# A change to a kernel

A Trainium2 kernel in Tile. Each change is traced through the code before it is run; then its result is given, and at the end why.

## The inputs

From the reference program:

~~~python
D_MODEL = 1024
BATCH = 1
SEQ = 256
DEPTH = 1
N_MEM = 256
EPS = 1e-6
GLA_HEADS = 4
GLA_DK = D_MODEL // 16
GLA_DV = D_MODEL // 8
GLA_RANK = 16
GLA_GATE_NORMALIZER = 16.0
GLA_CHUNK = 64
MOBA_HEADS = 4
MOBA_DH = D_MODEL // 16
MOBA_BLOCK = 256
MOBA_TOPK = 3
MOBA_QBLOCK = 128
MEM_HEADS = 4
MEM_DH = D_MODEL // 16
GLA_QK_W = GLA_HEADS * GLA_DK
GLA_V_W = GLA_HEADS * GLA_DV
MOBA_W = MOBA_HEADS * MOBA_DH
MEM_W = MEM_HEADS * MEM_DH
D_MIX = GLA_V_W + MOBA_W + MEM_W
IN_SPLITS = (GLA_QK_W, GLA_QK_W, GLA_V_W, GLA_V_W, GLA_RANK, MOBA_W, MOBA_W, MOBA_W, MEM_W)
D_IN = sum(IN_SPLITS)
N_GROUPS = 4
EXPERTS_PER_GROUP = 8
N_EXPERTS = N_GROUPS * EXPERTS_PER_GROUP
MOE_TOPK = 2
MOE_FF = D_MODEL // 2
MOE_BLOCK = 128
kernel_name = 'hymba_gla_moba_mem_hmoe_layer'
_drawn_inputs = setup_inputs
def setup_inputs(seed: int = 0) -> dict:
    key = jax.random.key(seed)
    ks = jax.random.split(key, 24)
    L = DEPTH
    def nrm(k, shape, fan_in):
        return jax.random.normal(k, shape, jnp.float32) * fan_in ** -0.5
    def gain(k, shape):
        return 1.0 + 0.02 * jax.random.normal(k, shape, jnp.float32)
    return {
        'x': jax.random.normal(ks[0], (BATCH, SEQ, D_MODEL), jnp.float32),
        'mem': jax.random.normal(ks[1], (BATCH, N_MEM, D_MODEL), jnp.float32),
        'attn_norm_g': gain(ks[2], (L, D_MODEL)),
        'mem_norm_g': gain(ks[3], (L, D_MODEL)),
        'w_in': nrm(ks[4], (L, D_MODEL, D_IN), D_MODEL),
        'w_gla_gk': nrm(ks[5], (L, GLA_RANK, GLA_QK_W), GLA_RANK),
        'b_gla_gk': 0.1 * jax.random.normal(ks[6], (L, GLA_QK_W), jnp.float32),
        'gla_out_norm_g': gain(ks[7], (L, GLA_DV)),
        'moba_q_norm_g': gain(ks[8], (L, MOBA_DH)),
        'moba_k_norm_g': gain(ks[9], (L, MOBA_DH)),
        'w_mem_kv': nrm(ks[10], (L, D_MODEL, 2 * MEM_W), D_MODEL),
        'mem_q_norm_g': gain(ks[11], (L, MEM_DH)),
        'mem_k_norm_g': gain(ks[12], (L, MEM_DH)),
        'w_out': nrm(ks[13], (L, D_MIX, D_MODEL), D_MIX),
        'ffn_norm_g': gain(ks[14], (L, D_MODEL)),
        'w_router_group': nrm(ks[15], (L, D_MODEL, N_GROUPS), D_MODEL),
        'b_router_group': 0.01 * jax.random.normal(ks[16], (L, N_GROUPS), jnp.float32),
        'w_router_expert': nrm(ks[17], (L, N_GROUPS, D_MODEL, EXPERTS_PER_GROUP), D_MODEL),
        'b_router_expert': 0.01 * jax.random.normal(ks[18], (L, N_GROUPS, EXPERTS_PER_GROUP), jnp.float32),
        'w_gate': nrm(ks[19], (L, N_EXPERTS, D_MODEL, MOE_FF), D_MODEL),
        'w_up': nrm(ks[20], (L, N_EXPERTS, D_MODEL, MOE_FF), D_MODEL),
        'w_down': nrm(ks[21], (L, N_EXPERTS, MOE_FF, D_MODEL), MOE_FF),
    }
def setup_inputs(seed=0):
    import zlib
    import numpy as np
    out = dict(_drawn_inputs(seed))
    spreads = {}
    factors = {'mem_norm_g': 8.0,
     'gla_out_norm_g': 25.131,
     'moba_q_norm_g': 29.929,
     'moba_k_norm_g': 29.432,
     'mem_q_norm_g': 8.0,
     'mem_k_norm_g': 8.0,
     'b_router_group': 62.178,
     'b_router_expert': 25.006,
     'b_gla_gk': 2.903,
     'ffn_norm_g': 8.0}
    for name, (base, spread) in spreads.items():
        noise = np.random.default_rng([zlib.crc32(name.encode()), seed]).standard_normal(out[name].shape)
        drawn = base * np.exp(spread * noise) if base else spread * noise
        out[name] = jnp.asarray(drawn.astype(out[name].dtype))
    for name, factor in factors.items():
        out[name] = (out[name] * factor).astype(out[name].dtype)
    return out
~~~

## The kernel

This version passes the check below. Parts that the changes do not touch are left out, as marked.

~~~python
from contextlib import ExitStack
import numpy as np
import concourse.bass as bass
import concourse.tile as tile
from concourse import mybir
from concourse.masks import make_identity
F32 = mybir.dt.float32
F32R = mybir.dt.float32r
BF16 = mybir.dt.bfloat16
I32 = mybir.dt.int32
U32 = mybir.dt.uint32
AF = mybir.ActivationFunctionType
# ... lines 13 to 15 left out
P = 128
T = 256
NT = T // P
D = 1024
KD = D // P
FF = 512
KF = FF // P
NE = 32
# ... lines 24 to 26 left out
NBLK = 16
EPS = 1e-6
BIG = 1e30
RING = 17
W4 = 4
LATE = 3
H4 = 4
SLOPES = [2.0 ** (-8.0 * (h + 1) / H4) for h in range(H4)]
def layer(tc, x, mem, attn_norm_g, mem_norm_g, w_in, w_gla_gk, b_gla_gk, gla_out_norm_g,
          moba_q_norm_g, moba_k_norm_g, w_mem_kv, mem_q_norm_g, mem_k_norm_g, w_out,
          ffn_norm_g, w_router_group, b_router_group, w_router_expert, b_router_expert,
          w_gate, w_up, w_down, out):
    nc = tc.nc
    with ExitStack() as ctx:
        const = ctx.enter_context(tc.tile_pool(name="const", bufs=1))
        keep = ctx.enter_context(tc.tile_pool(name="keep", bufs=1))
        oh_pool = ctx.enter_context(tc.tile_pool(name="oh", bufs=2))
        ring = ctx.enter_context(tc.tile_pool(name="ring", bufs=RING))
        psum = ctx.enter_context(tc.tile_pool(name="psum", bufs=1, space=PSUM))
        fctx = ctx.enter_context(ExitStack())
        stage = fctx.enter_context(tc.tile_pool(name="stage", bufs=2))
        work = fctx.enter_context(tc.tile_pool(name="work", bufs=4))
        small = fctx.enter_context(tc.tile_pool(name="small", bufs=2))
        load = nc.sync.dma_start
        def bank(tag, name):
            return psum.tile([P, 512], F32, tag=tag, name=name, bufs=4 if tag == "mm" else 2)
        def slot(name, dtype=F32):
            return ring.tile([P, 2048], dtype, tag="chunk", name=name)
        def chunk(src, name, shape, v=None):
            v = slot(name) if v is None else v
            if len(shape) == 2:
                v = v.rearrange("p (a b) -> p a b", a=shape[0])
            else:
                v = v.rearrange("p (a b c) -> p a b c", a=shape[0], b=shape[1])
            load(out=v, in_=src)
            return v
        def load_rows(src, t, name):
# ... lines 64 to 73 stand in the diff
        nc.gpsimd.memset(mhalf, -0.5)
        hT = [slot(f"hT{n}", F32R).rearrange("p (a b) -> p a b", a=KD) for n in range(2)]
# ... lines 76 to 122 stand in the diff
        posm = keep.tile([P, NT, NE], F32, name="posm")
        gates = keep.tile([P, NT, NE], F32, name="gates")
        blk_pos = keep.tile([P, NT, NBLK], F32, name="blk_pos")
        blk_gate = keep.tile([P, NT, NBLK], F32, name="blk_gate")
        blk_e = keep.tile([P, NBLK], F32, name="blk_e")
        blk_n = keep.tile([P, 1], I32, name="blk_n")
        cur = keep.tile([P, 1], F32, name="cur")
        tot = keep.tile([P, NE], F32, name="tot")
        dec = keep.tile([P, 8], F32, name="dec")
        def batch_onehot(b):
            oh = oh_pool.tile([P, NT, EB, C], F32, name=f"oh{b}", tag="oh")
            nc.vector.tensor_tensor(oh, iota_s.unsqueeze(1).unsqueeze(1).to_broadcast([P, NT, EB, C]),
                                    posm[:, :, EB * b:EB * b + EB].unsqueeze(3).to_broadcast([P, NT, EB, C]),
                                    op=ALU.is_equal)
            return oh
        def rstd_of(ss, n, width, name):
            ms = small.tile([P, n], F32, name="ms_" + name, tag="ms")
            nc.vector.tensor_scalar(ms, ss, 1.0 / width, EPS, op0=ALU.mult, op1=ALU.add)
            r = small.tile([P, n], F32, name="rs_" + name, tag="rs")
            nc.gpsimd.tensor_tensor(r, ms, mhalf[:, 0:n], op=ALU.pow)
            return r
        def split(src, hi, lo):
            nc.scalar.copy(hi, src)
            nc.vector.tensor_tensor(lo, src, hi.bitcast(F32), op=ALU.subtract)
        PASSES = ((0, 0), (0, 1), (1, 0))
        def split_w(src, name):
            n = src.shape[1]
# ... lines 150 to 192 stand in the diff
                                compare_op=ALU.is_ge, fill=0)
        nc.gpsimd.memset(amask[0:64, 64:128], 0)
        ltri = const.tile([P, P], BF16, name="ltri")
        nc.gpsimd.memset(ltri, 1.0)
        nc.gpsimd.affine_select(out=ltri, in_=ltri, pattern=[[1, P]], base=-1, channel_multiplier=-1,
# ... lines 198 to 260 stand in the diff
            qn = work.tile([P, 512], F32, name="qn_" + name, tag="w2")[:, 0:64 * n]
            nc.scalar.activation(qn, ps, AF.Square)
            ss = small.tile([P, n], F32, name="ss_" + name, tag="ss")
            nc.vector.tensor_reduce(ss, qn.rearrange("p (a b) -> p a b", b=64), axis=AX.X, op=ALU.add)
            r = rstd_of(ss, n, 64, name)
            nc.vector.tensor_tensor(qn.rearrange("p (a b) -> p a b", b=64), ps.rearrange("p (a b) -> p a b", b=64),
                                    r.unsqueeze(2).to_broadcast([P, n, 64]), op=ALU.mult)
            return qn
        def heads_T(qns, n, g0, dst, name):
            for t, qn in enumerate(qns):
                pt = bank("tr", f"ptn_{name}{t}").rearrange("p (a b) -> p a b", a=4)
                for j in range(n // 2):
                    nc.tensor.transpose(pt[:, j], qn[:, P * j:P * j + P], ident)
                a = n // 4
                nc.vector.tensor_tensor(dst[:, :, P * t:P * t + P].rearrange("p (a b) c -> p a b c", a=a),
                                        pt[:, 0:n // 2].rearrange("p (a b) c -> p a b c", a=a),
                                        graw[:, g0:g0 + a].unsqueeze(2).unsqueeze(3).to_broadcast([P, a, 2, P]),
                                        op=ALU.mult)
# ... lines 279 to 342 stand in the diff
            else:
                for par in range(2):
                    nc.vector.tensor_reduce(nm[:, par:4:2], sc[par], axis=AX.X, op=ALU.max, negate=True)
                srcs = [sc[h % 2][:, h // 2] for h in range(H4)]
            nc.vector.tensor_scalar(nm, nm, 0.125, None, op0=ALU.mult)
            for h in range(H4):
                nc.scalar.activation(pe[:, h, 0:n], srcs[h], AF.Exp, bias=nm[:, h:h + 1], scale=0.125,
                                     accum_out=den[:, h:h + 1])
            rd = small.tile([P, 4], F32, name="rd_" + name, tag="rd")
            nc.vector.reciprocal(rd, den)
            for h in range(H4):
                nc.vector.tensor_scalar(pe[:, h, 0:n], pe[:, h, 0:n], rd[:, h:h + 1], None, op0=ALU.mult)
            for jb in range(n // P):
                pt = bank("tr", f"ptp_{name}{jb}").rearrange("p (a b) -> p a b", a=4)
                for h in range(H4):
                    nc.tensor.transpose(pt[:, h], pe[:, h, P * jb:P * jb + P], ident)
                nc.scalar.copy(pT[:, jb, :, P * t:P * t + P], pt)
        def scores(qT, kT, t, n, name):
            ps = [bank("at", f"ps_{name}{par}").rearrange("p (a b) -> p a b", a=2)[:, :, 0:n] for par in range(2)]
            for pr in range(2):
                for par in range(2):
                    s = slice(64 * par, 64 * par + 64)
                    nc.tensor.matmul(ps[par][:, pr], qT[s, pr, P * t:P * t + P], kT[s, pr, 0:n], start=True, stop=True)
            return ps
        def pv(vals, pT, causal, k0, name):
            for pr in range(2):
                po = bank("at", f"po_{name}{pr}")[:, 0:T]
                for jb in range(NT):
                    j0 = P * jb if causal else 0
                    for par in range(2):
                        h = 2 * pr + par
                        d = slice(64 * par, 64 * par + 64)
                        nc.tensor.matmul(po[d, j0:T], vals[:, jb, 64 * h:64 * h + 64], pT[:, jb, h, j0:T],
                                         start=(jb == 0), stop=(jb == 1), skip_group_check=True)
                split(po, mix[1][:, 0, k0 + pr], mix[1][:, 1, k0 + pr])
        mbP = keep.tile([P, NT, H4, T], F32, name="mbP", tag="xn")
# ... lines 379 to 390 stand in the diff
            po = bank("mm", f"po_g{t}")
            for h in range(H4):
                nc.tensor.matmul(po[:, P * h:P * h + P], aT[h % 2][:, 2 * t + h // 2], vg[:, t, P * h:P * h + P],
                                 start=(h == 0), stop=False, skip_group_check=True)
            for pr in range(2):
                for cc in range(2):
                    c = 2 * t + cc
                    if c > 0:
                        nc.tensor.matmul(po[64 * cc:64 * cc + 64, 256 * pr:256 * pr + 256],
                                         qd[:, pr, 64 * c:64 * c + 64], st[c][:, pr], start=False, stop=True,
                                         skip_group_check=True)
            po_g.append(po)
        on = [sg1[:, 512 + 512 * t:1024 + 512 * t] for t in range(NT)]
        for t in range(NT):
            sq = work.tile([P, 512], F32, name=f"sq_g{t}", tag="w2")
            nc.scalar.activation(sq, po_g[t], AF.Square)
            ss = small.tile([P, 4], F32, name=f"ss_g{t}", tag="ss")
            nc.vector.tensor_reduce(ss, sq.rearrange("p (a b) -> p a b", b=P), axis=AX.X, op=ALU.add)
            r = rstd_of(ss, 4, P, f"g{t}")
# ... lines 410 to 416 stand in the diff
            softmax_T(scores(mqT, mkT, t, T, f"mm{t}"), T, None, mmP, t, f"mm{t}")
        for t, ps in enumerate(proj(w_r, hT, "p_r")):
            rs = work.tile([P, 512], F32, name=f"rs{t}", tag="w2")
            nc.scalar.activation(rs, ps, AF.Silu)
            nc.vector.tensor_tensor(on[t], on[t], rs, op=ALU.mult)
            pt = bank("tr", f"pt_g{t}").rearrange("p (a b) -> p a b", a=4)
            for h in range(H4):
                nc.tensor.transpose(pt[:, h], on[t][:, P * h:P * h + P], ident)
            tg = work.tile([P, 4, P], F32, name=f"tg_g{t}", tag="w2")
            nc.scalar.activation(tg, pt, AF.Copy, scale=gno)
# ... lines 427 to 433 stand in the diff
            wp = split_w(w_o[(k // 2 + 2) % 4][:, k % 2:k % 2 + 1], name)
            for t in ts:
                for half in range(2):
                    for n, (a, b) in enumerate(PASSES):
                        nc.tensor.matmul(po[t][half], mix[k // 4][:, a, k % 4, P * t:P * t + P],
                                         wp[b][:, 0, 512 * half:512 * half + 512],
# ... lines 440 to 456 stand in the diff
            xT = stage.tile([P, KD, P], F32, name=f"xT{t}", tag="hi")
# ... lines 458 to 470 stand in the diff
            return v.to_broadcast([P, NT, n])
        iota_e2, iota_g2 = (v.unsqueeze(1).to_broadcast([P, NT, NE]) for v in (iota_e, iota_g))
        gm = sm_tile([P, NT, 8], "gm")
        gi = sm_tile([P, NT, 8], "gi", U32)
        for t in range(NT):
            nc.vector.max(gm[:, t], lg[:, t, 0:8])
            nc.vector.max_index(gi[:, t], gm[:, t], lg[:, t, 0:8])
# ... lines 478 to 482 left out
        nc.vector.scalar_tensor_tensor(le, pen, -BIG, lg[:, :, 8:40], op0=ALU.mult, op1=ALU.add)
# ... lines 484 to 494 left out
        nc.vector.tensor_tensor(s1, iota_e2, wide(ef[:, :, 1:2], NE), op=ALU.is_equal)
        nc.vector.tensor_tensor(sel, s0, s1, op=ALU.add)
        pp = bank("at", "pp")
        nc.tensor.matmul(pp[:, 0:32], ltri, sel[:, 0], start=True, stop=True)
        nc.tensor.matmul(pp[:, 32:64], ones, sel[:, 0], start=True, stop=False)
        nc.tensor.matmul(pp[:, 32:64], ltri, sel[:, 1], start=False, stop=True)
        nc.vector.scalar_tensor_tensor(posm, pp[:, 0:64].rearrange("p (a b) -> p a b", a=NT), 1.0, sel,
# ... lines 502 to 508 stand in the diff
        den = sm_tile([P, NT], "dng")
        ex4 = sm_tile([P, NT, 4], "ex4")
        exl = sm_tile([P, NT, NE], "exl")
        for t in range(NT):
            nc.scalar.activation(ex4[:, t], lg[:, t, 0:4], AF.Exp, bias=ng[:, t, 0:1], accum_out=den[:, t:t + 1])
            nc.scalar.activation(exl[:, t], le[:, t], AF.Exp, bias=ng[:, t, 1:2])
        nc.vector.tensor_tensor(exl, exl, sel, op=ALU.mult)
        den2 = sm_tile([P, NT], "den2")
        nc.vector.tensor_reduce(den2, exl, axis=AX.X, op=ALU.add)
        nc.vector.tensor_tensor(den2, den2, den, op=ALU.mult)
        nc.vector.reciprocal(den, den2)
        nc.vector.tensor_tensor(gates, exl, wide(den.unsqueeze(2), NE), op=ALU.mult)
        pt = bank("at", "ptot")
        nc.tensor.matmul(pt[:, 0:32], ones, sel[:, 0], start=True, stop=False)
# ... lines 523 to 530 stand in the diff
        def gather(oh, name):
            xg = ex.tile([P, KD, P], F32, name="xg_" + name, tag="xg", bufs=1)
            pgs = [bank("tr", f"pg_{name}{q}").rearrange("p (a b) -> p a b", a=4) for q in range(2)]
            for t in range(NT):
                for q in range(2):
                    for j in range(4):
                        nc.tensor.matmul(pgs[q][:, j], xn[:, t, 4 * q + j], oh[:, t], start=(t == 0 and j == 0),
                                         stop=(t == NT - 1), skip_group_check=True)
            for q in range(2):
                nc.vector.tensor_tensor(xg[:, 4 * q:4 * q + 4], pgs[q],
                                        g_ffn[:, 4 * q:4 * q + 4].unsqueeze(2).to_broadcast([P, 4, P]), op=ALU.mult)
            return xg
        def swiglu_T(pg, pu, name):
            sg = ex.tile([P, FF], F32, name="sg_" + name, tag="sg", bufs=1)
            nc.scalar.activation(sg, pg, AF.Silu)
            nc.vector.tensor_tensor(sg, sg, pu, op=ALU.mult)
            ph = bank("tr", "ph_" + name).rearrange("p (a b) -> p a b", a=4)
            for j in range(KF):
                nc.tensor.transpose(ph[:, j], sg[:, P * j:P * j + P], ident)
            hT2 = ex.tile([P, KF, P], F32, name="hT2_" + name, tag="hT2")
            nc.scalar.copy(hT2, ph)
            return hT2
        def spread(ohg, name):
            ps = bank("tr", "pst_" + name)[:, 0:T]
            for t in range(NT):
                nc.tensor.transpose(ps[:, P * t:P * t + P], ohg[:, t], ident)
            sT = ex.tile([P, T], F32, name="sT_" + name, tag="sT")
            nc.scalar.copy(sT, ps)
            return sT
        def combine(sT, pdn, name, cols):
            n = pdn.shape[-1]
            y = ex.tile([P, 512], F32, name=f"y_{name}{cols}", tag="y", bufs=2)[:, 0:n]
            nc.scalar.copy(y, pdn)
            for t in range(NT):
                pc = bank("at", f"pc_{name}{t}{cols}")[:, 0:n]
                nc.tensor.matmul(pc, sT[:, P * t:P * t + P], y, start=True, stop=True)
                acc = x2[:, t, cols:cols + n]
                nc.vector.tensor_tensor(acc, acc, pc, op=ALU.add)
        def batch_gates(b, oh):
            ohg = ex.tile([P, NT, EB, C], F32, name=f"ohg{b}", tag="ohg", bufs=1)
# ... lines 571 to 576 left out
        tiles = {}
# ... lines 578 to 600 left out
        def batch(b, final=False):
# ... lines 602 to 631 left out
            else:
                prefetch(len(loads))
                for c in range(8):
# ... lines 635 to 643 left out
                    if c in (3, 5, 6, 7):
                        c0 = {3: 0, 5: 4}.get(c, c) * P
# ... lines 646 to 648 left out
        def overflow_blocks():
# ... lines 650 to 662 left out
            shp = [P, NBLK, NE]
# ... lines 664 to 688 left out
        def overflow():
            nblk = nc.values_load(blk_n[0:1, 0:1], min_val=0, max_val=NBLK)
            with tc.For_i(0, nblk, 1):
# ... lines 692 to 715 left out
                for i in range(KD):
                    for w, ps in ((w_gate, pg), (w_up, pu)):
                        wt = ex.tile([P, 1, FF], F32, name="ovw", tag="y", bufs=2)
                        src = w[0, bass.ds(e, 1)].rearrange("e (p i) f -> p e i f", i=KD)
# ... lines 720 to 723 left out
                for i in range(KF):
                    for half in range(2):
                        wt = ex.tile([P, 1, FF], F32, name="ovw", tag="y", bufs=2)
                        src = w_down[0, bass.ds(e, 1)].rearrange("e (i p) n -> p e i n", p=P)
# ... lines 728 to 742 left out
def kernel(**inputs):
# ... lines 744 to 747 left out
    for name in _INS:
        a = np.ascontiguousarray(inputs[name])
        arrays[f"in_{name}_dram"] = a
        args.append(nc.dram_tensor(f"in_{name}_dram", a.shape, mybir.dt.from_np(a.dtype), kind="ExternalInput").ap())
    args.append(nc.dram_tensor("out_0_dram", (1, T, D), F32, kind="ExternalOutput").ap())
# ... lines 753 to 756 left out
~~~

## The check

Each version is built for the chip and then run in the instruction-level simulator with its race detector on. The run must end, and the outputs must be finite and agree with the reference within bounds. A version can fail by a data race, a semaphore race, a deadlock, NaN or inf, wrong values, a read of memory that it has not written, or a refusal by the build. The simulator fills memory that was never written with NaN and refuses most reads of bytes that still belong to an earlier tile. Tile gives a tile its slot at its first write; tiles of one tag take their slots in the order in which the code first writes them, while other ready work may be reordered; a deadlock over slots is found when the kernel is built.

## Change 1, to the kernel above

~~~diff
--- before.py
+++ after.py
@@ -64,10 +64,6 @@
             r = work.tile([P, D], F32, name=name, tag="w4", bufs=W4)
             load(out=r, in_=src[0, P * t:P * t + P])
             return r
-        def load_p8(src, name):
-            t = const.tile([P, KD], F32, name=name)
-            load(out=t, in_=src[0].rearrange("(p i) -> p i", i=KD))
-            return t
         ident = const.tile([P, P], F32, name="ident")
         make_identity(nc, ident)
         mhalf = const.tile([P, 8], F32, name="mhalf")
@@ -76,47 +72,57 @@
         memT = [slot(f"memT{n}", F32R).rearrange("p (a b) -> p a b", a=KD) for n in range(2)]
         sg0, sg1, sh0, sh1 = slot("sg0"), slot("sg1"), slot("sh0"), slot("sh1")
         mix = [slot(f"mix{n}", F32R).rearrange("p (a b c) -> p a b c", a=2, b=4) for n in range(2)]
-        nc.vector.memset(sg0, 0.0)
-        nc.vector.memset(sg1, 0.0)
-        for s in (sh0, sh1):
+        for s in (sg0, sg1, sh0, sh1):
             nc.gpsimd.memset(s[:, 0:1], 0.0)
         for s in [m[:, 0, 0, 0:2] for m in mix] + [m[:, 0, 0:2] for m in hT + memT]:
             nc.gpsimd.memset(s.bitcast(F32), 0.0)
-        win = w_in[0].rearrange("(p i) e -> p i e", i=KD)
+        win = w_in[0].rearrange("(i p) e -> p i e", p=P)
+        def win_half(src, c0, name, h):
+            return chunk(src[:, 4 * h:4 * h + 4, c0:c0 + 512], f"{name}{h}", (4, 512))
         def win_chunk(src, c0, name):
-            return [chunk(src[:, 4 * h:4 * h + 4, c0:c0 + 512], f"{name}{h}", (4, 512)) for h in range(2)]
+            return [win_half(src, c0, name, h) for h in range(2)]
+        def load_gain(g, name):
+            t = work.tile([P, D], F32, name=name, tag="gain", bufs=1)
+            load(out=t, in_=g[0:1, :].broadcast_to([P, D]))
+            return t
         x2 = keep.tile([P, NT, D], F32, name="x2")
-        for t in range(NT):
-            load(out=x2[:, t], in_=x[0, P * t:P * t + P])
-        g_attn = load_p8(attn_norm_g, "g_attn")
+        load(out=x2[:, 0], in_=x[0, 0:P])
+        g_attn = load_gain(attn_norm_g, "g_attn")
+        load(out=x2[:, 1], in_=x[0, P:T])
+        w_mb = win_chunk(win, 1552, "w_mb")
         wlr = const.tile([P, KD, 16], F32, name="wlr")
         load(out=wlr, in_=win[:, :, 1536:1552])
-        w_qk = win_chunk(win, 0, "w_qk")
+        w_qk = [win_half(win, 0, "w_qk", 0)]
+        mems = [load_rows(mem, 0, "mem0")]
+        w_qk.append(win_half(win, 0, "w_qk", 1))
         wgk = work.tile([16, 256], F32, name="wgk", tag="w2")
         load(out=wgk, in_=w_gla_gk[0])
         bgk = const.tile([P, 2], F32, name="bgk")
         load(out=bgk, in_=b_gla_gk[0].rearrange("(n p) -> p n", p=P))
+        mems.append(load_rows(mem, 1, "mem1"))
+        g_mem = load_gain(mem_norm_g, "g_mem")
         graw = const.tile([P, 4], F32, name="graw")
         for c, g in enumerate((moba_q_norm_g, moba_k_norm_g, mem_q_norm_g, mem_k_norm_g)):
             for half in range(2):
-                load(out=graw[64 * half:64 * half + 64, c:c + 1], in_=g[0].rearrange("(p o) -> p o", o=1))
-        w_mb = win_chunk(win, 1552, "w_mb")
-        g_mem = load_p8(mem_norm_g, "g_mem")
+                nc.gpsimd.dma_start(out=graw[64 * half:64 * half + 64, c:c + 1], in_=g[0].rearrange("(p o) -> p o", o=1))
         w_v = win_chunk(win, 512, "w_v")
-        g_ffn = load_p8(ffn_norm_g, "g_ffn")
         gno = const.tile([P, 1], F32, name="gno")
         load(out=gno, in_=gla_out_norm_g[0].rearrange("(p o) -> p o", o=1))
+        g_ffn = const.tile([P, KD], F32, name="g_ffn")
+        load(out=g_ffn, in_=ffn_norm_g[0].rearrange("(p i) -> p i", i=KD))
+        w_kv = win_chunk(w_mem_kv[0].rearrange("(i p) e -> p i e", p=P), 0, "w_kv")
         wr = const.tile([P, KD, 40], F32, name="wr")
         nc.gpsimd.memset(wr[:, :, 4:8], 0.0)
-        load(out=wr[:, :, 0:4], in_=w_router_group[0].rearrange("(p i) g -> p i g", i=KD))
+        load(out=wr[:, :, 0:4], in_=w_router_group[0].rearrange("(i p) g -> p i g", p=P))
         for g in range(4):
-            load(out=wr[:, :, 8 + 8 * g:16 + 8 * g], in_=w_router_expert[0, g].rearrange("(p i) e -> p i e", i=KD))
+            load(out=wr[:, :, 8 + 8 * g:16 + 8 * g], in_=w_router_expert[0, g].rearrange("(i p) e -> p i e", p=P))
         br = const.tile([P, 40], F32, name="br")
         nc.gpsimd.memset(br[:, 4:8], -BIG)
         load(out=br[:, 0:4], in_=b_router_group[0:1, :].broadcast_to([P, 4]))
         load(out=br[:, 8:40], in_=b_router_expert.rearrange("l g e -> l (g e)").broadcast_to([P, 32]))
+        gfn = const.tile([P, KD], F32, name="gfn")
+        load(out=gfn, in_=ffn_norm_g[0].rearrange("(i p) -> p i", p=P))
         w_e = win_chunk(win, 2064, "w_e")
-        w_kv = win_chunk(w_mem_kv[0].rearrange("(p i) e -> p i e", i=KD), 0, "w_kv")
         w_r = win_chunk(win, 1024, "w_r")
         w_o = [chunk(w_out[0, 256 * c:256 * c + 256].rearrange("(k p) n -> p k n", p=P), f"w_o{c}", (2, D))
                for c in (2, 3, 0, 1)]
@@ -150,43 +156,35 @@
             parts = [stage.tile([P, n, 1024 // n], F32R, name=f"{name}_{k}", tag=k) for k in ("hi", "lo")]
             split(src, *parts)
             return parts
-        def norm(src, name):
+        def norm(src, g, name):
             junk = work.tile([P, D], BF16, name="junk_" + name, tag="w2")
             ss = small.tile([P, 1], F32, name="ss_" + name, tag="ss")
             nc.scalar.activation(junk, src, AF.Square, accum_out=ss)
             r = rstd_of(ss, 1, D, name)
-            xh = work.tile([P, KD, P], F32, name="xh_" + name, tag="w4", bufs=W4)
-            nc.vector.tensor_scalar(xh, src.rearrange("p (q i) -> p i q", i=KD), r, None, op0=ALU.mult)
+            xh = work.tile([P, D], F32, name="xh_" + name, tag="w4", bufs=W4)
+            nc.vector.scalar_tensor_tensor(xh, src, r, g, op0=ALU.mult, op1=ALU.mult)
             return xh
-        def norm_T(xh, t, g, dst, name):
+        def norm_T(xh, t, dst, name):
             for q in range(2):
                 pt = bank("tr", f"pt_{name}{q}").rearrange("p (a b) -> p a b", a=4)
                 for j in range(4):
-                    nc.tensor.transpose(pt[:, j], xh[:, 4 * q + j], ident)
-                tg = work.tile([P, 4, P], F32, name=f"tg_{name}{q}", tag="w2")
-                nc.vector.tensor_tensor(tg, pt, g[:, 4 * q:4 * q + 4].unsqueeze(2).to_broadcast([P, 4, P]), op=ALU.mult)
-                split(tg, *(d[:, 4 * q:4 * q + 4, P * t:P * t + P] for d in dst))
-        cmask = const.tile([P, 8, 64], BF16, name="cmask")
-        nc.vector.memset(cmask, 1.0)
-        nc.vector.memset(cmask[:, :, 0:1], 0.0)
-        wl = work.tile([P, KD, P], F32, name="wl", tag="w4", bufs=W4)
-        nc.vector.memset(wl, 0.0)
-        xhs = [norm(x2[:, t], f"x{t}") for t in range(NT)]
-        for t in range(NT):
-            norm_T(xhs[t], t, g_attn, hT, f"x{t}")
-        scr = const.tile([P, T], I32, name="scr")
+                    nc.tensor.transpose(pt[:, j], xh[:, 512 * q + P * j:512 * q + P * j + P], ident)
+                split(pt, *(d[:, 4 * q:4 * q + 4, P * t:P * t + P] for d in dst))
+        xhs = [norm(x2[:, t], g_attn, f"x{t}") for t in range(NT)]
+        for t in range(NT):
+            norm_T(xhs[t], t, hT, f"x{t}")
         def iota(dst, pattern, base=0, cm=0):
-            n = 1
-            for _, k in pattern:
-                n *= k
-            ti = scr[:, 0:n]
-            nc.gpsimd.iota(ti, pattern=pattern, base=base, channel_multiplier=cm)
-            nc.gpsimd.tensor_copy(dst, ti)
+            n = dst.bitcast(I32)
+            nc.gpsimd.iota(n, pattern=pattern, base=base, channel_multiplier=cm)
+            nc.gpsimd.tensor_copy(dst, n)
             return dst
         iota_s = iota(const.tile([P, C], F32, name="iota_s"), [[1, C]], base=1)
         iota_b = iota(const.tile([P, P], F32, name="iota_b"), [[1, P]], base=1)
         iota_e = iota(const.tile([P, NE], F32, name="iota_e"), [[1, NE]])
         iota_g = iota(const.tile([P, NE], F32, name="iota_g"), [[1, 4], [0, 8]])
+        rel = iota(const.tile([P, T], F32, name="rel"), [[-1, T]], base=P, cm=1)
+        nc.gpsimd.affine_select(out=rel, in_=rel, pattern=[[-1, T]], base=P, channel_multiplier=1,
+                                compare_op=ALU.is_ge, fill=BIG * 1e3)
         amask = const.tile([P, P], I32, name="amask")
         nc.gpsimd.memset(amask, 1)
         nc.gpsimd.affine_select(out=amask, in_=amask, pattern=[[1, P]], base=0, channel_multiplier=-1,
@@ -198,63 +196,15 @@
                                 compare_op=ALU.is_ge, fill=0.0)
         ones = const.tile([P, P], BF16, name="ones")
         nc.gpsimd.memset(ones, 1.0)
-        pqk = [bank("mm", f"pqk{n}").rearrange("p (a b) -> p a b", a=2) for n in range(2)]
-        for pc in range(4):
-            wp = split_w(w_qk[pc // 2][:, 2 * (pc % 2):2 * (pc % 2) + 2], f"wqk{pc}")
-            for ii in range(2):
-                i = 2 * pc + ii
-                for m in range(4):
-                    for n, (a, b) in enumerate(PASSES):
-                        nc.tensor.matmul(pqk[m // 2][:, m % 2], wp[b][:, ii, P * m:P * m + P], hT[a][:, i],
-                                         start=(i == 0 and n == 0 and m % 2 == 0), stop=(i == KD - 1 and n == 2),
-                                         skip_group_check=True)
-        nc.vector.tensor_copy(wl[:, :, 0:16], wlr)
-        wl2 = split_w(wl, "wl")
-        plr = bank("at", "plr")[:, 0:T]
-        for i in range(KD):
-            for n, (a, b) in enumerate(PASSES):
-                nc.tensor.matmul(plr, wl2[b][:, i], hT[a][:, i], start=(i == 0 and n == 0),
-                                 stop=(i == KD - 1 and n == 2))
-        lrT = work.tile([16, T], F32, name="lrT", tag="w2")
-        nc.scalar.copy(lrT, plr[0:16])
-        pz = bank("at", "pz").rearrange("p (a b) -> p a b", a=2)
-        for pr in range(2):
-            nc.tensor.matmul(pz[:, pr], wgk[:, P * pr:P * pr + P], lrT, start=True, stop=True)
-        pq, pk = pqk
-        shp = sh0.rearrange("p (n a b) -> p n a b", n=4, a=2)
-        zabs, gl = shp[:, 0], shp[:, 1]
-        for pr in range(2):
-            nc.scalar.activation(zabs[:, pr], pz[:, pr], AF.Abs, bias=bgk[:, pr:pr + 1])
-            nc.vector.tensor_scalar(gl[:, pr], pz[:, pr], bgk[:, pr:pr + 1], 0.0, op0=ALU.add, op1=ALU.min)
-        nc.scalar.activation(zabs, zabs, AF.Exp, scale=-1.0)
-        nc.scalar.activation(zabs, zabs, AF.Ln, bias=1.0)
-        nc.vector.tensor_tensor(gl, gl, zabs, op=ALU.subtract)
-        cumf, leftf = shp[:, 2], shp[:, 3]
-        cum = cumf.rearrange("p a (c b) -> p (a c) b", b=64)
-        left = leftf.rearrange("p a (c b) -> p (a c) b", b=64)
-        nc.vector.tensor_tensor_scan(cumf.rearrange("p a b -> p (a b)"), cmask.rearrange("p a b -> p (a b)"),
-                                     gl.rearrange("p a b -> p (a b)"), 0.0, op0=ALU.mult, op1=ALU.add)
-        e1 = work.tile([P, 2, T], F32, name="e1", tag="w2")
-        nc.scalar.activation(e1, cumf, AF.Exp, scale=1.0 / 16)
-        nc.vector.tensor_copy(dec, e1.rearrange("p a (c b) -> p (a c) b", b=64)[:, :, 63])
-        e2, e3 = zabs, gl
-        nc.scalar.activation(e2, cumf, AF.Exp, scale=-1.0 / 16)
-        nc.vector.tensor_tensor(left, cum[:, :, 63:64].to_broadcast([P, 8, 64]), cum, op=ALU.subtract)
-        nc.scalar.activation(e3, leftf, AF.Exp, scale=1.0 / 16)
-        qd, ki, ke = [
-            sg0[:, 512 * n:512 * n + 512].rearrange("p (a b) -> p a b", a=2) for n in range(3)]
-        nc.vector.scalar_tensor_tensor(qd, pq, 0.125, e1, op0=ALU.mult, op1=ALU.mult)
-        nc.vector.tensor_tensor(ki, pk, e2, op=ALU.mult)
-        nc.vector.tensor_tensor(ke, pk, e3, op=ALU.mult)
         def proj(wc, src, name):
             ps = [bank("mm", f"{name}{t}") for t in range(NT)]
-            for pc in range(4):
-                wp = split_w(wc[pc // 2][:, 2 * (pc % 2):2 * (pc % 2) + 2], f"{name}w{pc}")
-                for ii in range(2):
-                    i = 2 * pc + ii
-                    for t in range(NT):
+            for h in range(2):
+                wps = [split_w(wc[h][:, 2 * c:2 * c + 2], f"{name}w{h}{c}") for c in range(2)]
+                for t in range(NT):
+                    for ii in range(4):
+                        i = 4 * h + ii
                         for n, (a, b) in enumerate(PASSES):
-                            nc.tensor.matmul(ps[t], src[a][:, i, P * t:P * t + P], wp[b][:, ii],
+                            nc.tensor.matmul(ps[t], src[a][:, i, P * t:P * t + P], wps[ii // 2][b][:, ii % 2],
                                              start=(i == 0 and n == 0), stop=(i == KD - 1 and n == 2))
             return ps
         def head_norm(ps, n, name):
@@ -279,64 +229,80 @@
         mbT = sh1[:, 0:1024].rearrange("p (a b) -> p a b", a=4)
         vg = sh1[:, 1024:2048].rearrange("p (a b) -> p a b", a=NT)
         mbn = [head_norm(ps, 8, f"mb{t}") for t, ps in enumerate(proj(w_mb, hT, "p_mb"))]
-        for t in range(NT):
-            norm_T(norm(load_rows(mem, t, f"mem{t}"), f"m{t}"), t, g_mem, memT, f"m{t}")
-        for t, ps in enumerate(proj(w_v, hT, "p_v")):
-            nc.scalar.copy(vg[:, t], ps)
+        wl = [work.tile([P, KD, 16], F32R, name=f"wl{n}", tag="w2") for n in range(2)]
+        split(wlr, *wl)
+        plr = bank("at", "plr")[:, 0:32].rearrange("p (a b) -> p a b", a=NT)
+        for t in range(NT):
+            for i in range(KD):
+                for n, (a, b) in enumerate(PASSES):
+                    nc.tensor.matmul(plr[:, t], hT[a][:, i, P * t:P * t + P], wl[b][:, i],
+                                     start=(t == 0 and i == 0 and n == 0), stop=(i == KD - 1 and n == 2),
+                                     skip_group_check=True)
+        lr = small.tile([P, NT, 16], F32, name="lr", bufs=1)
+        nc.scalar.copy(lr, plr)
+        ptl = bank("tr", "pt_lr")[0:16, 0:T]
+        for t in range(NT):
+            nc.tensor.transpose(ptl[:, P * t:P * t + P], lr[:, t], ident)
+        lrT = work.tile([16, T], F32, name="lrT", tag="w2")
+        nc.scalar.copy(lrT, ptl)
+        pz = bank("at", "pz").rearrange("p (a b) -> p a b", a=2)
+        for pr in range(2):
+            nc.tensor.matmul(pz[:, pr], wgk[:, P * pr:P * pr + P], lrT, start=True, stop=True)
+        cmask = sg0[:, 0:512]
+        nc.gpsimd.memset(cmask, 1.0)
+        nc.gpsimd.memset(cmask.rearrange("p (a b) -> p a b", b=64)[:, :, 0:1], 0.0)
+        shp = sh0.rearrange("p (n a b) -> p n a b", n=4, a=2)
+        zabs, gl = shp[:, 0], shp[:, 1]
+        for pr in range(2):
+            nc.scalar.activation(zabs[:, pr], pz[:, pr], AF.Abs, bias=bgk[:, pr:pr + 1])
+            nc.vector.tensor_scalar(gl[:, pr], pz[:, pr], bgk[:, pr:pr + 1], 0.0, op0=ALU.add, op1=ALU.min)
+        nc.scalar.activation(zabs, zabs, AF.Exp, scale=-1.0)
+        nc.scalar.activation(zabs, zabs, AF.Ln, bias=1.0)
+        nc.vector.tensor_tensor(gl, gl, zabs, op=ALU.subtract)
+        cumf, leftf = shp[:, 2], shp[:, 3]
+        cum = cumf.rearrange("p a (c b) -> p (a c) b", b=64)
+        left = leftf.rearrange("p a (c b) -> p (a c) b", b=64)
+        nc.vector.tensor_tensor_scan(cumf.rearrange("p a b -> p (a b)"), cmask, gl.rearrange("p a b -> p (a b)"),
+                                     0.0, op0=ALU.mult, op1=ALU.add)
+        e1 = work.tile([P, 2, T], F32, name="e1", tag="w2")
+        nc.scalar.activation(e1, cumf, AF.Exp, scale=1.0 / 16)
+        nc.vector.tensor_copy(dec, e1.rearrange("p a (c b) -> p (a c) b", b=64)[:, :, 63])
+        e2, e3 = zabs, gl
+        nc.scalar.activation(e2, cumf, AF.Exp, scale=-1.0 / 16)
+        nc.vector.tensor_tensor(left, cum[:, :, 63:64].to_broadcast([P, 8, 64]), cum, op=ALU.subtract)
+        nc.scalar.activation(e3, leftf, AF.Exp, scale=1.0 / 16)
+        pqk = [bank("mm", f"pqk{n}").rearrange("p (a b) -> p a b", a=2) for n in range(2)]
+        for pc in range(4):
+            wp = split_w(w_qk[pc // 2][:, 2 * (pc % 2):2 * (pc % 2) + 2], f"wqk{pc}")
+            for ii in range(2):
+                i = 2 * pc + ii
+                for m in range(4):
+                    for n, (a, b) in enumerate(PASSES):
+                        nc.tensor.matmul(pqk[m // 2][:, m % 2], wp[b][:, ii, P * m:P * m + P], hT[a][:, i],
+                                         start=(i == 0 and n == 0 and m % 2 == 0), stop=(i == KD - 1 and n == 2),
+                                         skip_group_check=True)
+        pq, pk = pqk
+        qd, ki, ke = [
+            sg0[:, 512 * n:512 * n + 512].rearrange("p (a b) -> p a b", a=2) for n in range(3)]
+        nc.vector.scalar_tensor_tensor(qd, pq, 0.125, e1, op0=ALU.mult, op1=ALU.mult)
+        nc.vector.tensor_tensor(ki, pk, e2, op=ALU.mult)
+        nc.vector.tensor_tensor(ke, pk, e3, op=ALU.mult)
+        zero = nc.gpsimd.memset
+        zero(sg0[:, 1536:2048], 0.0)
+        for c in range(4):
+            zero(sg1[:, 512 * c:512 * c + 512], 0.0)
+        for t in range(NT):
+            norm_T(norm(mems[t], g_mem, f"m{t}"), t, memT, f"m{t}")
         heads_T(mbn, 8, 0, mbT, "mb")
-        ken = left.rearrange("p a b -> p (a b)").rearrange("p (a b c) -> p a b c", a=NT, b=2)
-        pt = bank("tr", "pt_ke").rearrange("p (a b) -> p a b", a=4)
-        for t in range(NT):
-            for pr in range(2):
-                nc.tensor.transpose(pt[:, 2 * t + pr], ke[:, pr, P * t:P * t + P], ident)
-        nc.scalar.copy(ken.rearrange("p a b c -> p (a b) c"), pt)
-        aT = [s.rearrange("p (a b) -> p a b", a=4) for s in (sg0[:, 1536:2048], sg1[:, 0:512])]
-        pa = [bank("at", f"pa{par}").rearrange("p (a b) -> p a b", a=4) for par in range(2)]
-        for t in range(NT):
-            for pr in range(2):
-                for par in range(2):
-                    s = slice(64 * par, 64 * par + 64)
-                    nc.tensor.matmul(pa[par][:, 2 * t + pr], ki[s, pr, P * t:P * t + P], qd[s, pr, P * t:P * t + P],
-                                     start=True, stop=True)
-        for par in range(2):
-            nc.vector.copy_predicated(aT[par], amask.unsqueeze(1).to_broadcast([P, 4, P]), pa[par])
-        st = [None] + [sg1[:, 512 * c:512 * c + 512].rearrange("p (a b) -> p a b", a=2) for c in (1, 2, 3)]
-        pd = [bank("mm", f"pd{c}").rearrange("p (a b) -> p a b", a=2) for c in range(3)]
-        for cs in ((0, 1), (2,)):
-            for pr in range(2):
-                for c in cs:
-                    s = slice(64 * (c % 2), 64 * (c % 2) + 64)
-                    nc.tensor.matmul(pd[c][:, pr], ken[s, c // 2, pr], vg[s, c // 2, 256 * pr:256 * pr + 256],
-                                     start=True, stop=True)
-        for c in range(3):
-            for pr in range(2):
-                for par in range(2):
-                    d = slice(64 * par, 64 * par + 64)
-                    f = slice(P * par, P * par + P)
-                    if c == 0:
-                        nc.vector.tensor_copy(st[1][d, pr, f], pd[c][d, pr, f])
-                    else:
-                        nc.vector.scalar_tensor_tensor(
-                            st[c + 1][d, pr, f], st[c][d, pr, f], dec[d, 4 * pr + c:4 * pr + c + 1],
-                            pd[c][d, pr, f], op0=ALU.mult, op1=ALU.add)
-        vb = zabs.rearrange("p a b -> p (a b)").rearrange("p (a b) -> p a b", a=NT)
-        mqT = gl
-        mqn = []
-        for t, ps in enumerate(proj(w_e, hT, "p_e")):
-            nc.scalar.copy(vb[:, t], ps[:, 0:256])
-            mqn.append(head_norm(ps[:, 256:512], 4, f"mq{t}"))
         def softmax_T(sc, n, mask_t, pT, t, name):
             nm = small.tile([P, 4], F32, name="nm_" + name, tag="nm")
             den = small.tile([P, 4], F32, name="den_" + name, tag="den")
             pe = work.tile([P, 4, T], F32, name="pe_" + name, tag="w4", bufs=W4)
             if mask_t is not None:
                 sm = pe
-                rel = work.tile([P, T], F32, name=f"rel{t}", tag="w2")
-                iota(rel, [[-1, T]], base=P * t, cm=1)
-                nc.gpsimd.affine_select(out=rel, in_=rel, pattern=[[-1, T]], base=P * t, channel_multiplier=1,
-                                        compare_op=ALU.is_ge, fill=BIG * 1e3)
+                rl = rel[:, T - n:T]
                 for h in range(H4):
-                    nc.vector.scalar_tensor_tensor(sm[:, h, 0:n], rel[:, 0:n], -8.0 * SLOPES[h],
+                    nc.vector.scalar_tensor_tensor(sm[:, h, 0:n], rl, -8.0 * SLOPES[h],
                                                    sc[h % 2][:, h // 2], op0=ALU.mult, op1=ALU.add)
                 nc.vector.tensor_reduce(nm, sm[:, :, 0:n], axis=AX.X, op=ALU.max, negate=True)
                 srcs = [sm[:, h, 0:n] for h in range(H4)]
@@ -379,12 +345,56 @@
         for t in range(NT):
             n = P * (t + 1)
             softmax_T(scores(mbT[:, 0:2], mbT[:, 2:4], t, n, f"mb{t}"), n, t, mbP, t, f"mb{t}")
+        for t, ps in enumerate(proj(w_v, hT, "p_v")):
+            nc.scalar.copy(vg[:, t], ps)
+        ken = left.rearrange("p a b -> p (a b)").rearrange("p (a b c) -> p a b c", a=NT, b=2)
+        pt = bank("tr", "pt_ke").rearrange("p (a b) -> p a b", a=4)
+        for t in range(NT):
+            for pr in range(2):
+                nc.tensor.transpose(pt[:, 2 * t + pr], ke[:, pr, P * t:P * t + P], ident)
+        nc.scalar.copy(ken.rearrange("p a b c -> p (a b) c"), pt)
+        aT = [s.rearrange("p (a b) -> p a b", a=4) for s in (sg0[:, 1536:2048], sg1[:, 0:512])]
+        pa = [bank("at", f"pa{par}").rearrange("p (a b) -> p a b", a=4) for par in range(2)]
+        for t in range(NT):
+            for pr in range(2):
+                for par in range(2):
+                    s = slice(64 * par, 64 * par + 64)
+                    nc.tensor.matmul(pa[par][:, 2 * t + pr], ki[s, pr, P * t:P * t + P], qd[s, pr, P * t:P * t + P],
+                                     start=True, stop=True)
+        for par in range(2):
+            nc.vector.copy_predicated(aT[par], amask.unsqueeze(1).to_broadcast([P, 4, P]), pa[par])
+        st = [None] + [sg1[:, 512 * c:512 * c + 512].rearrange("p (a b) -> p a b", a=2) for c in (1, 2, 3)]
+        pd = [bank("mm", f"pd{c}").rearrange("p (a b) -> p a b", a=2) for c in range(3)]
+        for cs in ((0, 1), (2,)):
+            for pr in range(2):
+                for c in cs:
+                    s = slice(64 * (c % 2), 64 * (c % 2) + 64)
+                    nc.tensor.matmul(pd[c][:, pr], ken[s, c // 2, pr], vg[s, c // 2, 256 * pr:256 * pr + 256],
+                                     start=True, stop=True)
+        for c in range(3):
+            for pr in range(2):
+                for par in range(2):
+                    d = slice(64 * par, 64 * par + 64)
+                    f = slice(P * par, P * par + P)
+                    if c == 0:
+                        nc.vector.tensor_copy(st[1][d, pr, f], pd[c][d, pr, f])
+                    else:
+                        nc.vector.scalar_tensor_tensor(
+                            st[c + 1][d, pr, f], st[c][d, pr, f], dec[d, 4 * pr + c:4 * pr + c + 1],
+                            pd[c][d, pr, f], op0=ALU.mult, op1=ALU.add)
         mkT = cumf
         mv = ken.rearrange("p a b c -> p a (b c)")
         mkn = []
         for t, ps in enumerate(proj(w_kv, memT, "p_kv")):
             nc.scalar.copy(mv[:, t], ps[:, 256:512])
             mkn.append(head_norm(ps[:, 0:256], 4, f"mk{t}"))
+        heads_T(mkn, 4, 3, mkT, "mk")
+        vb = zabs.rearrange("p a b -> p (a b)").rearrange("p (a b) -> p a b", a=NT)
+        mqT = gl
+        mqn = []
+        for t, ps in enumerate(proj(w_e, hT, "p_e")):
+            nc.scalar.copy(vb[:, t], ps[:, 0:256])
+            mqn.append(head_norm(ps[:, 256:512], 4, f"mq{t}"))
         heads_T(mqn, 4, 2, mqT, "mq")
         po_g = []
         for t in range(NT):
@@ -410,7 +420,6 @@
             nc.vector.tensor_tensor(on[t].rearrange("p (a b) -> p a b", b=P),
                                     po_g[t].rearrange("p (a b) -> p a b", b=P),
                                     r.unsqueeze(2).to_broadcast([P, 4, P]), op=ALU.mult)
-        heads_T(mkn, 4, 3, mkT, "mk")
         pv(vb, mbP, True, 0, "mb")
         mmP = keep.tile([P, NT, H4, T], F32, name="mmP", tag="xn")
         for t in range(NT):
@@ -427,7 +436,7 @@
             split(tg, *(mix[0][:, n, :, P * t:P * t + P] for n in range(2)))
         pv(mv, mmP, False, 2, "mm")
         xn = keep.tile([P, NT, KD, P], F32, name="xn", tag="xn")
-        nc.vector.tensor_tensor(wr, wr, g_ffn.unsqueeze(2).to_broadcast([P, KD, 40]), op=ALU.mult)
+        nc.vector.tensor_tensor(wr, wr, gfn.unsqueeze(2).to_broadcast([P, KD, 40]), op=ALU.mult)
         lg = small.tile([P, NT, 40], F32, name="lg", bufs=1)
         po = [[bank("mm", f"p_o{t}{half}") for half in range(2)] for t in range(NT)]
         def out_proj(k, ts, name):
@@ -440,17 +449,14 @@
                                          start=(k == 4 and n == 0), stop=(k == 3 and n == 2))
         for k in (4, 5, 6, 7, 0, 1, 2, 3):
             out_proj(k, range(NT), f"wo{k}")
-        xps, rss = [], []
-        for t in range(NT):
-            xp = work.tile([P, KD, P], F32, name=f"xp{t}", tag="w4", bufs=W4)
+        rss = []
+        for t in range(NT):
             ssh = small.tile([P, 2], F32, name=f"ssh{t}", tag="ssh")
             for half in range(2):
-                c = slice(512 * half, 512 * half + 512)
-                dst = xp[:, :, 64 * half:64 * half + 64]
-                nc.vector.tensor_tensor(dst, po[t][half].rearrange("p (q i) -> p i q", i=KD),
-                                        x2[:, t, c].rearrange("p (q i) -> p i q", i=KD), op=ALU.add)
-                junk = work.tile([P, KD, 64], F32, name=f"junk2_{t}{half}", tag="w2")
-                nc.scalar.activation(junk, dst, AF.Square, accum_out=ssh[:, half:half + 1])
+                xs = x2[:, t, 512 * half:512 * half + 512]
+                nc.vector.tensor_tensor(xs, xs, po[t][half], op=ALU.add)
+                junk = work.tile([P, 512], F32, name=f"junk2_{t}{half}", tag="w2")
+                nc.scalar.activation(junk, xs, AF.Square, accum_out=ssh[:, half:half + 1])
             ss = small.tile([P, 1], F32, name=f"ss2_{t}", tag="ss")
             nc.vector.tensor_tensor(ss, ssh[:, 0:1], ssh[:, 1:2], op=ALU.add)
             rss.append(rstd_of(ss, 1, D, f"f{t}"))
@@ -458,13 +464,12 @@
             for q in range(2):
                 pt = bank("tr", f"pt_f{t}{q}").rearrange("p (a b) -> p a b", a=4)
                 for j in range(4):
-                    nc.tensor.transpose(pt[:, j], xp[:, 4 * q + j], ident)
+                    nc.tensor.transpose(pt[:, j], x2[:, t, 512 * q + P * j:512 * q + P * j + P], ident)
                 (nc.vector.tensor_copy, nc.scalar.copy)[q](xT[:, 4 * q:4 * q + 4], pt)
             pl = bank("at", f"pl{t}")[:, 0:40]
             for i in range(KD):
                 nc.tensor.matmul(pl, xT[:, i], wr[:, i], start=(i == 0), stop=(i == KD - 1))
             nc.vector.scalar_tensor_tensor(lg[:, t], pl, rss[t], br, op0=ALU.mult, op1=ALU.add)
-            xps.append(xp)
         def sm_tile(shape, name, dtype=F32):
             return small.tile(shape, dtype, name=name, bufs=1)
         def wide(v, n):
@@ -502,7 +507,7 @@
                                        op0=ALU.add, op1=ALU.mult)
         oh0 = batch_onehot(0)
         for t in range(NT):
-            nc.scalar.activation(xn[:, t], xps[t], AF.Copy, scale=rss[t])
+            nc.scalar.activation(xn[:, t], x2[:, t].rearrange("p (q i) -> p i q", i=KD), AF.Copy, scale=rss[t])
         ng = sm_tile([P, NT, 2], "ng")
         nc.vector.tensor_scalar(ng[:, :, 0:1], gm[:, :, 0:1], -1.0, None, op0=ALU.mult)
         nc.vector.tensor_scalar(ng[:, :, 1:2], em[:, :, 0:1], -1.0, None, op0=ALU.mult)
@@ -523,8 +528,6 @@
         nc.tensor.matmul(pt[:, 0:32], ones, sel[:, 1], start=False, stop=True)
         nc.vector.tensor_copy(tot, pt[:, 0:32])
         nc.vector.memset(cur, 0.0)
-        for t in range(NT):
-            nc.gpsimd.tensor_copy(x2[:, t].rearrange("p (q i) -> p i q", i=KD), xps[t])
         fctx.close()
         late = ctx.enter_context(tc.tile_pool(name="late", bufs=LATE))
         ex = ctx.enter_context(tc.tile_pool(name="ex", bufs=2))
~~~

### Trace

1. The diff, hunk by hunk.
 - `load_p8` goes.
 - Loads: sg0 and sg1 get one-column memsets. `win` becomes "(i p)". `load_gain` uses tag "gain" with bufs=1. The order is now x2[0], g_attn, x2[1], w_mb, wlr, w_qk0, mem0, w_qk1, wgk, bgk, mem1, g_mem, w_v, gno, g_ffn, w_kv, wr, br, gfn, w_e, w_r, w_o. The graw loads move to gpsimd.
 - `norm` multiplies by a gain row and `norm_T` splits straight from PSUM. `iota` works in place through a bitcast. `rel` becomes a const.
 - The q/k and gate block leaves its place and `proj` takes two weight pairs per half.
 - After the mb projection: wl0 and wl1 on tag "w2", plr, lr, pt_lr, lrT, pz, the scan, pqk, zeroing, memory norms, `heads_T(mbn)`.
 - The v projection, ke transposes and states move after the mb softmax. `heads_T(mkn)` moves earlier.
 - gfn scales wr. The residual is added in place in x2, xn is read from x2, and the x2 copy-back is removed.

2. Ring slots: hT 2, memT 2, sg/sh 4, mix 2 make 10, and RING is 17, so 7 remain. w_mb 2, w_qk 2, w_v 2 and w_kv0 fill them. w_kv1 takes its slot when w_mb0 is done. Could anything needed for the mb projection queue behind w_kv1 on sync? x2, g_attn and w_mb are ahead of it. wr, br and gfn are behind it, but only the router uses them. That order makes progress.

3. Tag "gain", one slot: g_mem waits for g_attn, whose last readers are the two `scalar_tensor_tensor` calls for x0 and x1. Those need x2, g_attn and `mhalf`, all issued before the g_mem load. Closed by the load order.

4. Tag "w4", four slots: mem0, mem1, xh_x0, xh_x1 in first-write order. The fifth, xh_m0, waits for xh_x0, which the x transposes release. No cycle among these.

5. The D permutation: "(i p)" puts row 128i+p of w_in at partition p. `norm_T` transposes columns `512 * q + P * j`, so chunk i=4q+j holds features 128i+p. These agree for i=0, 4 and 7. The router uses wr "(i p)", gfn "(i p)" and transposes of x2 in the same blocks. The gather keeps xn as "p (q i) -> p i q" with g_ffn "(p i)". All consistent.

6. rel holds 128 + p - c. For t=0, n=128 the slice `rel[:, T - n:T]` starts at c=128, giving p - c'. For t=1, n=256 it starts at c=0, giving 128 + p - c. Both equal the former values, and the fill lands where the difference is negative.

7. sg0: cmask fills columns 0:512 and qd later overwrites them. The scan reads cmask earlier in code, so Tile orders the later write after that read. Columns 1536:2048 and sg1 are zeroed before `copy_predicated` and before the partial st writes. The bytes are defined.

8. Tag "w2" in `work`, `bufs=4`, with no override on these tiles. First writes in code order: wgk (load), junk_x0, junk_x1, qn_mb0, qn_mb1, wl0, wl1, lrT, e1, and later junk_m0. Last readers:
 - wgk: `nc.tensor.matmul(pz[:, pr], wgk[:, P * pr:P * pr + P], lrT, ...)`.
 - junk_x0 and junk_x1: nothing reads them, so they free after their Square.
 - qn_mb0 and qn_mb1: the transposes in `heads_T(mbn, 8, 0, mbT, "mb")`, which now stands after the memory norms.
 - wl0 and wl1: the plr matmuls.

9. Running it: wgk takes slot 0. The junks pass through slots 1 and 2 and free. qn_mb0 and qn_mb1 take two, giving three held. `split(wlr, *wl)` first writes wl0 by `nc.scalar.copy(hi, src)`, the fourth slot. Then `nc.vector.tensor_tensor(lo, src, ...)` writes wl1, and no slot is left. Question: can one of the four free without wl1?

10. wl0 is read by the subtract that writes wl1 (`hi.bitcast(F32)`) and by plr passes; not free. wgk frees after pz, which needs lrT, which needs ptl, lr, then plr, and plr has pass (0, 1) reading wl[1]. Not free; besides, lrT itself is a later w2 tile.

11. qn_mb0 and qn_mb1: their transposes depend only on qn and ident as data. Could a scheduler run them early? Their target is `bank("tr", "ptn_mb0")`, with two slots for tag "tr". Earlier in code on that tag come pt_lr, then pt_m00 and its fellows. Tiles of one tag are first written in code order, so ptn_mb0 cannot be written before pt_lr. pt_lr is written by transposes of `lr`, the copy of plr, which needs wl1. The cycle closes: wl1 → slot of qn_mb → ptn_mb0 → pt_lr → lr → plr → wl1.

12. Check of the count against the older code: there wgk was finished before the mb projection, wl lived on "w4", and the most it held at once was mqn 2 and mkn 2, which is four. That fits bufs=4, so the constant stands. In the new order wgk, two qn, wl0 and wl1 make five.

13. Remaining places: plr opens one accumulation start for its bank, at t=0, i=0. The Trainium skill's PSUM page says a `first_mm` clears the bits of its whole bank on the quadrants written, so t=1's first write overwrites on clear bits; the single start is sound. The graw loads on gpsimd are plain copies. pt_lr uses 16 partitions and 256 columns, within one bank.

14. Weighing: values, layouts and bytes hold up, and the ring, w4 and gain tags make progress. The w2 demand of five live tiles on four slots, with release blocked through the "tr" order, does not depend on timing. The forecast is that the build finds a slot deadlock at wl1.

Verdict before the run: it deadlocks (chance of passing: 5 in 100).

### Result

The version deadlocked.

~~~text
DeadlockException: Deadlock detected!
Tile wl1_348 (needed by I-350, InstTensorTensor from kernel.py::152) is waiting for a slot of tag 'w2' of pool 'work' (bufs=4); all of that tag's slots are held by qn_mb0_329, qn_mb1_338, wgk_123, wl0_347.
Tile p_kvw10_hi_816 (needed by I-818, InstTensorCopy from kernel.py::151) is waiting for a slot of tag 'hi' of pool 'stage' (bufs=2); all of that tag's slots are held by p_kvw00_hi_784, p_kvw01_hi_788.
Tile w_o0_177 (needed by I-178, InstDMACopy from kernel.py::61) is waiting for a slot of tag 'chunk' of pool 'ring' (bufs=17); all of that tag's slots are held by hT0_86, hT1_87, memT0_88, memT1_89, mix0_94, mix1_95, sg0_90, sg1_91, sh0_92, sh1_93, w_e0_165, w_e1_167, w_kv1_150, w_o2_173, w_o3_175, w_r0_169, w_r1_171.
If the tiles on a line above must be live at the same time, raise bufs= for their tag or give some of them another tag.
  line 756, in kernel: with tile.TileContext(nc) as tc:
~~~

## Trying a fix

Steps 9 to 11 found it: wl1_348 finds all four w2 slots held by qn_mb0_329, qn_mb1_338, wgk_123 and wl0_347. The repair must drop one live slot; both [P, KD, 16] halves fit one slot sized for [P, 512], without enlarging SBUF.

~~~diff
--- before.py
+++ after.py
@@ -230,5 +230,6 @@
         vg = sh1[:, 1024:2048].rearrange("p (a b) -> p a b", a=NT)
         mbn = [head_norm(ps, 8, f"mb{t}") for t, ps in enumerate(proj(w_mb, hT, "p_mb"))]
-        wl = [work.tile([P, KD, 16], F32R, name=f"wl{n}", tag="w2") for n in range(2)]
+        wlt = work.tile([P, 2, KD, 16], F32R, name="wlt", tag="w2")
+        wl = [wlt[:, n] for n in range(2)]
         split(wlr, *wl)
         plr = bank("at", "plr")[:, 0:32].rearrange("p (a b) -> p a b", a=NT)
~~~

Now wgk, both qn_mb tiles and wlt make exactly four. The plr matmuls free wlt, lrT takes its slot, and pz then frees wgk and lrT for e1 and junk_m0, so the memory norms reach heads_T(mbn). The waits on p_kvw10_hi and w_o0 should clear behind that. No space is added. The remaining risk is a wrong value, hidden by the deadlock; it seems modest. Chance of passing: 82 in 100.

The patched version passed the check.

The run confirms that one `wlt` tile in place of two ends the slot deadlock, and that no value fault was hidden behind it; it was not run on a chip. The waits on `p_kvw10_hi` and `w_o0` went with it, as forecast. The patch cures the fault and keeps the whole change. The tag has no spare slot at that point, and `lrT` needs none: it is made from `plr`, whose matmuls must have read both halves of `wlt` by then.

## Why change 1 failed

The rule, from `bufs=4` on pool `work`: the fifth live tile of a tag with no override waits for a release, and the build finds a deadlock when each possible release depends on the tile that waits.

Before the change, `wgk` was done with before the `mbn` tiles existed. `wl` lived on "w4", and `split_w` put its two halves on the `stage` tags "hi" and "lo", so neither half took a `w2` slot.

On a chip. The build stops while the instructions are being ordered, so no program exists and nothing reaches a chip.

The trace in hindsight. The forecast was right, and by the reported cause. Steps 9 to 11 decided it, and they hold: the count in step 9 and the closed cycle of steps 10 and 11. Step 12's five against `bufs=4` recounts, as do step 2's 10 plus 7 ring slots. Step 14's statement that the ring makes progress holds apart from this cycle: the message shows `w_o0` waiting on `chunk`, and the patched version passes with that tag unchanged. The trace did not follow tag `hi`; its wait was downstream, since it too cleared without an edit to that tag. The patched version also keeps the layouts of step 5, the `rel` slice of step 6 and the single start of step 13, and it passed the check.

To carry over. When a block is moved between the writes of some tiles and their last reader, count the live tiles of each shared tag at the new place. Then check whether each holder's release depends, also through the first-write order of another tag such as "tr", on the tile that waits.
